# A change to a kernel

A Trainium2 kernel in raw Bass. Each change is traced through the code before it is run; then its result is given, and at the end why.

## The inputs

From the reference program:

~~~python
D_MODEL = 1024
BATCH = 1
SEQ = 512
DEPTH = 2
A_HEADS = 4
A_NOPE = 64
A_ROPE = 32
A_V = 64
Q_LORA = 192
KV_LORA = 128
ROPE_THETA = 10000.0
B_HEADS = 4
B_DIM = 64
DILATED_PATTERNS = ((128, 1), (512, 4), (2048, 16))
DIL_BLOCK = 128
C_HEADS = 4
C_DIM = 64
IDX_HEADS = 8
IDX_DIM = 32
IDX_TOPK_MAX = 256
D_HEADS = 4
D_QK = 32
D_V = 64
BRANCH_WIDTH = 256
MIX_WIDTH = 4 * BRANCH_WIDTH
NUM_BUCKETS = 32
MAX_DISTANCE = 2048
BIAS_HEADS = B_HEADS + C_HEADS + D_HEADS
Q_BLOCK = 128
NEG_INF = -1e30
EPS = 1e-6
SPLIT_SIZES = (
    Q_LORA, KV_LORA, A_ROPE, BRANCH_WIDTH,
    BRANCH_WIDTH, BRANCH_WIDTH, BRANCH_WIDTH, BRANCH_WIDTH,
    BRANCH_WIDTH, BRANCH_WIDTH, BRANCH_WIDTH, IDX_HEADS * IDX_DIM, IDX_DIM, IDX_HEADS, BRANCH_WIDTH,
    2 * D_HEADS * D_QK, 2 * D_HEADS * D_QK, D_HEADS * D_V, BRANCH_WIDTH,
)
IN_COLS = sum(SPLIT_SIZES)
kernel_name = "hybrid_mla_dilated_dsa_diff_parallel_heads"
_drawn_inputs = setup_inputs
def setup_inputs(seed: int = 0) -> dict:
    key = jax.random.key(seed)
    ks = jax.random.split(key, 12)
    nrm = jax.random.normal
    return {
        "x": nrm(ks[0], (BATCH, SEQ, D_MODEL), jnp.float32),
        "w_in": nrm(ks[1], (DEPTH, D_MODEL, IN_COLS), jnp.float32) * D_MODEL ** -0.5,
        "w_out": nrm(ks[2], (DEPTH, MIX_WIDTH, D_MODEL), jnp.float32) * MIX_WIDTH ** -0.5,
        "norm_pre": 1.0 + 0.05 * nrm(ks[3], (DEPTH, D_MODEL), jnp.float32),
        "norm_post": 1.0 + 0.05 * nrm(ks[4], (DEPTH, D_MODEL), jnp.float32),
        "mla_q_norm": 1.0 + 0.05 * nrm(ks[5], (DEPTH, Q_LORA), jnp.float32),
        "mla_kv_norm": 1.0 + 0.05 * nrm(ks[6], (DEPTH, KV_LORA), jnp.float32),
        "mla_w_uq": nrm(ks[7], (DEPTH, Q_LORA, A_HEADS * (A_NOPE + A_ROPE)), jnp.float32) * Q_LORA ** -0.5,
        "mla_w_ukv": nrm(ks[8], (DEPTH, KV_LORA, A_HEADS * (A_NOPE + A_V)), jnp.float32) * KV_LORA ** -0.5,
        "diff_lambda": 0.1 * nrm(ks[9], (DEPTH, 4, D_QK), jnp.float32),
        "diff_subln": 1.0 + 0.05 * nrm(ks[10], (DEPTH, D_V), jnp.float32),
        "rel_bias": 0.5 * nrm(ks[11], (NUM_BUCKETS, BIAS_HEADS), jnp.float32),
    }
def setup_inputs(seed=0):
    import zlib
    import numpy as np
    out = dict(_drawn_inputs(seed))
    spreads = {}
    factors = {'mla_q_norm': 3.823}
    for name, (base, spread) in spreads.items():
        noise = np.random.default_rng([zlib.crc32(name.encode()), seed]).standard_normal(out[name].shape)
        drawn = base * np.exp(spread * noise) if base else spread * noise
        out[name] = jnp.asarray(drawn.astype(out[name].dtype))
    for name, factor in factors.items():
        out[name] = (out[name] * factor).astype(out[name].dtype)
    return out
~~~

## The kernel

This version passes the check below. Parts that the changes do not touch are left out, as marked.

~~~python
from contextlib import ExitStack
import numpy as np
import concourse.bass as bass
from concourse import mybir
F32 = mybir.dt.float32
F32R = mybir.dt.float32r
ALU = mybir.AluOpType
ACT = mybir.ActivationFunctionType
AX_X = mybir.AxisListType.X
P = 128
DEPTH, SEQ, DM = 2, 512, 1024
NB = SEQ // P
KC = DM // P
HD = 64
HEADS = 4
A_QK, A_ROPE, QL, KVL = 96, 32, 192, 128
IDXH, DQK = 8, 32
TOPK = 128
NEG = -1e30
MARK = -3.0e38
EPS = 1e-6
BUCKETS = 32
A_LOADS = 11
TABLE_W = SEQ + P
OFF = {}
# ... lines 26 to 31 left out
IN_COLS = _at
GROUPS = [
# ... lines 34 to 50 left out
NGI = len(GROUPS)
NGO = 4
NG = NGI + NGO
GO_W = DM // NGO
GW = 264
GI = {g[0]: i for i, g in enumerate(GROUPS)}
WIDTH = [sum(w for _, w in g[1]) for g in GROUPS] + [GO_W] * NGO
SLOTS = 3
SEL_BLOCKS = (3, 2, 1)
N_CONSTS = 13
TOPK_ROUNDS = 3 * TOPK // 8
BRANCHES = "DBCA"
JOBS = [(b, h) for b in BRANCHES for h in range(HEADS)]
NJ = len(JOBS)
MAPS = [2 if b == "D" else 1 for b, _ in JOBS]
PV_JOBS = [(j, j + 1) for j in range(0, NJ, 2)]
PV_OF = {j: i for i, jobs in enumerate(PV_JOBS) for j in jobs}
NPV = len(PV_JOBS)
NPD = HEADS // 2
A_Q, A_KV = NPV, NPV + 1
WID = [P * (q + 1) for q in range(NB)]
POFF = [P * q * (q + 1) // 2 for q in range(NB)]
PACK = POFF[-1] + WID[-1]
TOFF = [sum(P * (NB - k) for k in range(kb)) for kb in range(NB)]
HEAD_UNITS = [("u", 0), ("u", 1), ("unit", "cv", 0), ("u", 2), ("unit", "cv", 1), ("u", 3), ("unit", "cv", 2),
              ("unit", "cv", 3)]
FIRST_START = [("hmean", 0), ("hnorm", 0), ("u", 0), ("hmean", 1), ("half", 0), ("hnorm", 1), ("hmean", 2), ("u", 1),
               ("unit", "cv", 0), ("hnorm", 2), ("hmean", 3), ("half", 1), ("u", 2), ("unit", "cv", 1), ("hnorm", 3),
               ("half", 2), ("u", 3), ("unit", "cv", 2), ("half", 3), ("unit", "cv", 3)]
NEXT_START = [
# ... lines 81 to 86 left out
SCHEDULE = """
# ... lines 88 to 112 left out
        step = tuple(int(w) if w.isdigit() else w for w in words)
# ... lines 114 to 119 left out
STEPS = layer_steps()
WIDE_ORDER = [s[1] for s in STEPS if s[0] == "wide"]
NWIDE = len(WIDE_ORDER)
def sequence():
    seq = [(0, s) for s in FIRST_START]
    for l in range(DEPTH):
        seq += [(l, s) for s in STEPS[len(HEAD_UNITS):]] + [(l, ("y01",))]
        for tb in range(NB):
            seq += [(l, ("y", tb))]
            for s in NEXT_START[tb] if l + 1 < DEPTH else [tb]:
                seq += [(l, ("hupdate", s)) if isinstance(s, int) else (l + 1, s)]
    return seq
SEQUENCE = sequence()
# ... lines 133 to 137 left out
        if step[1] in ("cv", "dv", "bv", "ckv"):
# ... lines 139 to 145 left out
def highs_of(step):
    if step[0] == "u":
        return [True, True]
    if step[0] == "unit":
        return [units_of(step) == ["dve"]]
    return [False] * len(units_of(step))
UNIT_AT, UNIT_READER, UNIT_HIGH, UNIT_TURNED = {}, [], [], []
for _s in STEPS:
    UNIT_AT[_s] = len(UNIT_READER)
# ... lines 155 to 157 left out
NU = len(UNIT_READER)
def emptied(n, who):
    full, rest = divmod(n + 1, NU)
    return full * UNIT_READER.count(who) + UNIT_READER[:rest].count(who)
def highs(n):
    full, rest = divmod(n + 1, NU)
    return full * UNIT_HIGH.count(True) + UNIT_HIGH[:rest].count(True)
ROOTS = [(l, s) for l, s in SEQUENCE if s[0] in ("hmean", "dsum", "aroot", "y")]
ROOT_AT = {r: i for i, r in enumerate(ROOTS)}
def y_count(l, c, tb):
    return l * NGO * NB + (c * NB + tb + 1 if c < 2 else 2 * NB + 2 * tb + c - 1)
NS_IDX = IDXH * (NB - 1)
NSJ = NB * sum(MAPS)
S_AT = [NB * sum(MAPS[:j]) for j in range(NJ + 1)]
NS = NS_IDX + NSJ
STACKED = [("qi", 0), ("qi", 1), ("dq", 0), ("dq", 1), ("dk", 0), ("dk", 1)]
STACK_DMAS = 3
STACK_AT = {("unit", "qi", 1): 0, ("unit", "dq", 0): 1, ("unit", "dq", 1): 2, ("unit", "dv", 3): 3,
            ("unit", "dk", 1): 4, ("unit", "gd", 0): 5}
MIX_ORDER = [6, 7, 2, 3, 4, 5, 0, 1]
EARLY = 4
def probs_buffers(j):
    return [2 * (j % 2), 2 * (j % 2) + 1] if JOBS[j][0] == "D" else [j % 4]
def last_user(j):
    mine = set(probs_buffers(j))
    for i in range(j - 1, -1, -1):
        if mine & set(probs_buffers(i)):
            return i
    return None
def group_ended_by(step):
    if step[0] != "unit":
        return None
    _, cols, token = GROUPS[GI[step[1]]]
    last = NB - 1 if token else (sum(w for _, w in cols) + P - 1) // P - 1
    return GI[step[1]] if step[2] == last else None
LOW_KS = 2
CONVERT_AFTER = {3: 3, 5: 5}
def convert_steps():
    at = {("u", 2): [1], ("unit", "cv", 3): [2], ("y01",): [NGI + 3], ("y", 0): [NG]}
    for g in range(3, NGI + 3):
        freed = next(i for i, s in enumerate(STEPS) if group_ended_by(s) == g - SLOTS)
        cost = 0
        for s in STEPS[freed + 1:]:
            cost += {"unit": 1 if s[0] == "unit" and GROUPS[GI[s[1]]][2] else 2, "pv": 1}.get(s[0], 0)
            if cost >= CONVERT_AFTER.get(g, 4):
                break
        at.setdefault(s, []).append(g)
    return at
CONVERT_AT = convert_steps()
LAST_UNIT = [UNIT_AT[s] for g in range(NGI) for s in STEPS if group_ended_by(s) == g]
def trunk(nc, x, w_in, w_out, norm_pre, norm_post, mla_q_norm, mla_kv_norm, mla_w_uq, mla_w_ukv,
          diff_lambda, diff_subln, rel_bias, onehot, headrows, rope_in, turn_kr_in, ident_in, out):
    lam_init = [0.8 - 0.6 * float(np.exp(-0.3 * l)) for l in range(DEPTH)]
    h_dram = nc.dram_tensor("h_dram", [SEQ, DM], F32, kind="Internal").ap()
    parts_dram = nc.dram_tensor("parts_dram", [2, P, 2, SEQ], F32, kind="Internal").ap()
    strips_dram = nc.dram_tensor("strips_dram", [13, P, SEQ], F32, kind="Internal").ap()
    asum_dram = nc.dram_tensor("asum_dram", [2, SEQ], F32, kind="Internal").ap()
    table_dram = nc.dram_tensor("table_dram", [13, TABLE_W], F32, kind="Internal").ap()
    with ExitStack() as ctx:
# ... lines 217 to 219 left out
        def room(name, nbytes):
            arena[name] = top[0]
            top[0] += (nbytes + 31) // 32 * 32
            assert top[0] <= nc.sbuf_usable_end, (name, top[0] - nc.sbuf_usable_end)
        def at(name, room_name, shape, dt, skip=0):
            return nc.alloc_sbuf_tensor_at(name, shape, dt, offset=arena[room_name] + skip)
        KB = 1024
# ... lines 227 to 253 left out
        uT = at("uT", "uT", [P, 2, KC, SEQ], F32R)
        mix = at("mix", "uT", [P, 2, KC, SEQ], F32R)
        gate = at("gate", "gate", [P, KC, SEQ], F32)
        probs = [at(f"probs{i}", f"probs{i}", [P, PACK], F32) for i in range(4)]
        turned = [at(f"turned{i}", f"turned{i}", [P, PACK], F32) for i in range(2)]
        values = [at(f"values{i}", f"values{i}", [P, NB, HEADS * HD], F32) for i in range(2)]
        hX = at("hX", "X", [P, NB, DM], F32)
        qidx = at("qidx", "X", [P, IDXH, SEQ], F32R)
        dqk = [at(f"dqk{c}", "YX"[c], [P, 2, 4, SEQ], F32R) for c in range(2)]
        cqk = at("cqk", "X", [P, 2, 2, 2, SEQ], F32R)
        bqk = at("bqk", "Y", [P, 2, 2, 2, SEQ], F32R)
        aqk = at("aqk", "Y", [P, 2, HEADS, SEQ], F32)
        yg = at("yg", "Y", [P, NB, DM], F32)
        staging = at("staging", "staging", [P, 2, 2, SEQ], F32R)
        dsq = at("dsq", "staging", [P, SEQ], F32)
        sq = at("sq", "sq", [P, 3, SEQ], F32)
        arow = at("arow", "sq", [P, SEQ], F32)
        ones = at("ones", "sq", [P, HD], F32, skip=6 * KB)
        select = at("select", "select", [P, PACK - P], F32)
        kidx = at("kidx", "kidx", [P, SEQ], F32R)
# ... lines 274 to 278 left out
        latkv_low = at("latkv_low", "latent", [P, SEQ], F32R, skip=4 * KB)
        latq_high = at("latq_high", "sq", [P, SEQ], F32R)
        lat_both = at("lat_both", "sq", [P, SEQ], F32R, skip=2 * KB)
        latkv_high = at("latkv_high", "sq", [P, SEQ], F32R, skip=4 * KB)
        wuq = at("wuq", "wuq", [P, 2, HEADS, P], F32)
        wuq_low = at("wuq_low", "wuq", [P, 2, HEADS, P], F32R)
        wuq_high = at("wuq_high", "staging", [P, 2, HEADS, P], F32R, skip=4 * KB)
        wukv = at("wukv", "wukv", [P, 2, HEADS * HD], F32)
        wukv_low = at("wukv_low", "wukv", [P, 2, HEADS * HD], F32R)
        wukv_high = at("wukv_high", "kidx", [P, 2, HEADS * HD], F32R)
        rope = at("rope", "rope", [P, SEQ], F32)
        rowq = at("rowq", "select", [P, SEQ], F32)
        rowkv = at("rowkv", "select", [P, SEQ], F32, skip=2 * KB)
        u = [at(f"u{i}", f"probs{i}", [P, DM], F32) for i in range(2)]
        waste = at("waste", "probs2", [P, DM], F32)
        gpre = at("gpre", "turned0", [P, DM], F32)
        grow = at("grow", "turned0", [1, DM], F32)
        ones_row = at("ones_row", "turned1", [1, P], F32)
        gpost = at("gpost", "turned1", [P, DM], F32)
# ... lines 298 to 304 left out
        def tiny(name, shape):
            n = (4 * int(np.prod(shape[1:])) + 31) // 32 * 32
            t = nc.alloc_sbuf_tensor_at(name, shape, F32, offset=tiny_at[0])
            tiny_at[0] += n
            assert tiny_at[0] <= top[0]
            return t
# ... lines 311 to 332 left out
        bank = ctx.enter_context(nc.psum_tensor("bank", [P, 8, 512], F32))
        WORK, SCORE, TURN, PV = 0, 2, 5, 7
        gspread = bank[:, TURN:TURN + 2, :].rearrange("p b c -> p (b c)")
        def unit_bank(n):
            l, i = divmod(n, NU)
            if UNIT_TURNED[i]:
                return SCORE + i % 2
            if i == NU - 1:
                return WORK + 1
            return WORK + (l * (NU - sum(UNIT_TURNED)) + i - sum(UNIT_TURNED[:i])) % 2
        def sem(name):
            return ctx.enter_context(nc.semaphore(name))
# ... lines 345 to 359 left out
        unit_ready, high_written = sem("unit_ready"), sem("high_written")
        emptied_by = {"act": sem("emptied_by_act"), "dve": sem("emptied_by_dve")}
        parts_stored = [sem(f"parts_stored{i}") for i in range(2)]
        stack_loaded = [sem(f"stack_loaded{i}") for i in range(len(STACKED))]
        scores_ready, relu_done, index_added = sem("scores_ready"), sem("relu_done"), sem("index_added")
        select_done, bias_ready = sem("select_done"), sem("bias_ready")
        shifted, exp_done, probs_ready = sem("shifted"), sem("exp_done"), sem("probs_ready")
        asum_stored, asum_loaded = sem("asum_stored"), sem("asum_loaded")
        inv_ready, wide_ready = sem("inv_ready"), sem("wide_ready")
        turn_ready, turn_emptied = sem("turn_ready"), sem("turn_emptied")
        pv_ready, pv_emptied = sem("pv_ready"), sem("pv_emptied")
        d_squared, lat_squared = sem("d_squared"), sem("lat_squared")
        row_ready = sem("row_ready")
        lat_high, lat_split = sem("lat_high"), sem("lat_split")
        mix_high, mix_low = sem("mix_high"), sem("mix_low")
        y_ready, y_squared, y_emptied = sem("y_ready"), sem("y_squared"), sem("y_emptied")
        wa_high, wa_split = sem("wa_high"), sem("wa_split")
        vector_step, lam_exp = sem("vector_step"), sem("lam_exp")
        out_stored = sem("out_stored")
        def wait_unit_emptied(eng, n):
            who = UNIT_READER[n % NU]
            eng.wait_ge(emptied_by[who], emptied(n, who))
        def wait_w_loaded(eng, g):
            eng.wait_ge(w_loaded[g % SLOTS], 16 * sum(len(GROUPS[i % NG][1]) if i % NG < NGI else 1
                                                      for i in range(g % SLOTS, g + 1, SLOTS)))
        def wait_w_used(eng, g):
            l, i = divmod(g, NG)
            if i < NGI:
                eng.wait_ge(unit_ready, l * NU + LAST_UNIT[i] + 1)
            else:
                eng.wait_ge(y_ready, y_count(l, i - NGI, NB - 1))
        def jobs_scored(l, j):
            return l * NSJ + S_AT[j + 1]
        def gate_of(i):
            br, h = JOBS[PV_JOBS[i][0]]
            return 2 * "ABCD".index(br) + h // 2
        def wait_gated(eng, l, k):
            if k >= 6:
                wait_unit_emptied(eng, l * NU + UNIT_AT[("spread", k - 6)])
            else:
                j = {2: 5, 3: 7, 4: 9, 5: 11, 0: 13, 1: 15}[k]
                eng.wait_ge(pv_emptied, l * NPV + PV_OF[j] + 1)
# ... lines 402 to 404 left out
        def _(sp):
# ... lines 406 to 423 left out
            def spread(row, n):
                return bass.AP(tensor=row.tensor, offset=row.offset, ap=[[0, P], [1, n]])
# ... lines 426 to 455 left out
            STRIP_ROW = {"B": 0, "C": 4, "D": 8}
            def spread_rows(a, b):
                shifts = bass.AP(tensor=table_dram.tensor, offset=table_dram.offset + a * TABLE_W + P - 1,
                                 ap=[[TABLE_W, b - a], [-1, P], [1, SEQ]])
                sp.dma_start(strips_dram[a:b], shifts).then_inc(strips_stored, 16)
            def load_strip(dst, row):
                return sp.dma_start(dst, strips_dram[row])
            for l, step in SEQUENCE:
# ... lines 464 to 473 left out
                if step in STACK_AT:
# ... lines 475 to 478 left out
                    if c == 1 and name != "qi":
                        sp.wait_ge(scores_ready, l * NS + NS_IDX // (2 if name == "dq" else 1))
                    sp.wait_ge(parts_stored[s % 2], 16 * (3 * l + s // 2 + 1))
                    for r, part in enumerate((0, 1, 0) if name == "dk" else (0, 0, 1)):
                        rows = slice(DQK * r, DQK * (r + 1))
                        dst = qidx[rows, 4 * c:4 * c + 4, :] if name == "qi" else dqk[c][rows, int(name == "dk"), :, :]
                        src = parts_dram[s % 2, :, part, :].rearrange("(m p) t -> p m t", p=DQK)
                        sp.dma_start(dst.bitcast(F32), src).then_inc(stack_loaded[s], 16)
                g = group_ended_by(step)
                if g is not None:
                    load_group(l * NG + g + SLOTS)
                if step[0] == "unit" and step[1:] in STACKED:
                    s = STACKED.index(step[1:])
                    wait_unit_emptied(sp, l * NU + UNIT_AT[step])
                    before = 6 * l + s - 2
                    if before >= 0:
                        sp.wait_ge(stack_loaded[before % 6], 16 * STACK_DMAS * (before // 6 + 1))
                    sp.dma_start(parts_dram[s % 2], staging[:, s % 2].bitcast(F32)).then_inc(parts_stored[s % 2], 16)
                if step == ("idx", 0):
                    for h in range(HEADS):
                        if l > 0:
                            sp.wait_ge(shifted, jobs_scored(l - 1, 8 + h))
                        load_strip(strips[:, h, :], STRIP_ROW["D"] + h).then_inc(strips_loaded[h], 16)
                if step[0] == "norm" and JOBS[step[1]][0] in "DB":
                    j = step[1]
                    h = JOBS[j][1]
                    sp.wait_ge(shifted, jobs_scored(l, j))
                    if l == 0 and j == 0:
# ... lines 507 to 509 left out
                if step == ("norm", 3):
                    hr = A_ROPE // 2
                    for chunk, to, first, n in ((0, 0, 0, P), (1, 0, P, HD), (1, HD, P, HD)):
                        rows = mla_w_uq[l, first:first + n, :].rearrange("p (h d) -> p h d", h=HEADS)
                        dst = wuq[to:to + n, chunk, :, :]
                        sp.dma_start(dst[:, :, 0:A_QK], rows).then_inc(a_loaded, 16)
                        sp.dma_start(dst[:, :, A_QK:A_QK + hr], rows[:, :, A_QK - hr:A_QK]).then_inc(a_loaded, 16)
                        sp.dma_start(dst[:, :, A_QK + hr:P], rows[:, :, HD:HD + hr]).then_inc(a_loaded, 16)
                    pairs = mla_w_ukv[l].rearrange("p (h t d) -> p t h d", h=HEADS, t=2)
                    for t in range(2):
# ... lines 520 to 578 left out
            def root(r):
                pool.wait_ge(means_ready, r + 1)
                n = 1 if ROOTS[r][1][0] in ("y", "hmean") else 8
                nc.gpsimd.tensor_tensor(roots[:, r, 0:n], means[:, r % 2, 0:n], minus_half[:, 0:n], ALU.pow
                                        ).then_inc(roots_ready, 1)
# ... lines 584 to 602 left out
        def _(act):
            relus = [0]
            def high(g):
                if g >= DEPTH * NG:
                    return
                wait_w_loaded(act, g)
                w = WIDTH[g % NG]
                for half in range(2):
                    ks = slice(4 * half, 4 * half + 4)
                    nc.scalar.activation(w_high[:, g % SLOTS, ks, 0:w], w_raw[:, g % SLOTS, ks, 0:w], ACT.Copy
                                         ).then_inc(w_high_done, 1)
            squared = {squares_summed: 0, y_squared: 0}
            def waste_free(done):
                for what, n in squared.items():
                    if n:
                        act.wait_ge(what, n)
                squared[done] += 1
            def square_h(l, tb):
                waste_free(squares_summed)
                if l == 0:
                    act.wait_ge(h_loaded[tb], 16)
                else:
                    act.wait_ge(h_updated, (l - 1) * NB + tb + 1)
                nc.scalar.activation(waste[:], hX[:, tb, :], ACT.Square, accum_out=sumsq[:, tb:tb + 1]
                                     ).then_inc(squares_summed, 1)
            def square_y(l, tb, half):
                waste_free(y_squared)
                act.wait_ge(y_ready, y_count(l, 2 * half + 1, tb))
                nc.scalar.activation(waste[:, 0:512], bank[:, 2 * tb + half, :], ACT.Square,
                                     accum_out=ysq[:, tb, half:half + 1]).then_inc(y_squared, 1)
            def high_u(l, tb):
                for half in range(2):
                    n = l * NU + UNIT_AT[("u", tb)] + half
                    act.wait_ge(unit_ready, n + 1)
                    nc.scalar.activation(uT[:, 0, 4 * half:4 * half + 4, tb * P:(tb + 1) * P],
                                         bank[:, unit_bank(n), :].rearrange("p (k t) -> p k t", k=4),
                                         ACT.Copy).then_inc(high_written, 1)
            for l, step in SEQUENCE:
# ... lines 641 to 655 left out
                if kind == "unit":
# ... lines 657 to 660 left out
                    if step[1:] in STACKED:
                        s = STACKED.index(step[1:])
                        if s >= 2:
                            act.wait_ge(parts_stored[s % 2], 16 * (3 * l + s // 2))
                    if name in ("bv",):
                        act.wait_ge(pv_ready, l * NPV + NPD)
                    if name in ("bq", "bk"):
                        act.wait_ge(scores_ready, l * NS + NS_IDX + S_AT[2])
                    if name in ("cqq", "ck"):
                        act.wait_ge(scores_ready, l * NS + NS_IDX + S_AT[4])
                    act.wait_ge(unit_ready, n + 1)
                    if name in ("cv", "dv", "bv"):
                        v = values[1] if name == "cv" else values[0]
                        if name == "cv":
                            nc.scalar.activation(wi[:, c, :], b[:, 256:264], ACT.Copy)
                        nc.scalar.activation(v[:, c, :], b[:, 0:256], ACT.Copy).then_inc(emptied_by["act"], 1)
                    elif step[1:] == ("cq", 0):
                        nc.scalar.activation(latq[:, 0, :], b, ACT.Copy).then_inc(emptied_by["act"], 1)
                    elif step[1:] == ("cq", 1):
                        nc.scalar.activation(latq[0:HD, 1, :], b[0:HD, :], ACT.Copy)
                        nc.scalar.activation(kidx[64:96, :], b[96:128, :], ACT.Copy)
                        nc.scalar.activation(kidx[0:32, :], b[96:128, :], ACT.Copy).then_inc(high_written, 1)
                    elif name == "ckv":
                        nc.scalar.activation(latkv[:], b, ACT.Copy).then_inc(emptied_by["act"], 1)
                    elif name[0] == "g":
                        k = 2 * "abcd".index(name[1]) + c
                        nc.scalar.activation(gate[:, k, :], b, ACT.Tanh, scale=0.5).then_inc(high_written, 1)
                    else:
                        if step[1:] in STACKED:
                            dst = staging[:, STACKED.index(step[1:]) % 2, 0, :]
                        else:
                            qk = cqk if name[0] == "c" else bqk
                            dst = qk[:, int(name[1] == "k"), 0, c, :]
                        nc.scalar.activation(dst, b, ACT.Copy, scale=scale).then_inc(high_written, 1)
                if kind not in ("y01", "y"):
                    for g in CONVERT_AT.get(step, ()):
                        high(l * NG + g)
                if kind == "idx":
                    for q in SEL_BLOCKS:
                        n = l * NS + step[1] * 3 + SEL_BLOCKS.index(q)
                        act.wait_ge(scores_ready, n + 1)
                        if relus[0] >= 4:
                            act.wait_ge(index_added, relus[0] - 3)
# ... lines 704 to 706 left out
                if kind == "scores":
                    j = step[1]
                    for i in range(step[2], step[3]):
                        m, q = divmod(i, NB)
                        act.wait_ge(shifted, l * NSJ + S_AT[j] + i + 1)
                        pr = probs[probs_buffers(j)[m]][:, POFF[q]:POFF[q] + WID[q]]
                        nc.scalar.activation(pr, pr, ACT.Exp, bias=negmax[:, j % 4, m, q:q + 1], scale=-1.0,
# ... lines 714 to 734 left out
                if kind == "wide":
# ... lines 736 to 740 left out
                    if i >= A_Q:
                        r = ROOT_AT[l, ("aroot",)]
                        act.wait_ge(roots_ready, r + 1)
                        nc.scalar.activation(wide[at % 2][:].rearrange("p q h d -> p q (h d)"),
                                             roots[:, r, NB * (i - A_Q):NB * (i - A_Q + 1)].unsqueeze(2)
                                             .to_broadcast([P, NB, P]), ACT.Copy).then_inc(wide_ready, 1)
                        continue
                    j = PV_JOBS[i][0]
                    if i < NPD:
                        r = ROOT_AT[l, ("dsum", i)]
                        act.wait_ge(roots_ready, r + 1)
                        nc.scalar.activation(wide[at % 2][:].rearrange("p q h d -> p (q h) d"),
                                             roots[:, r, :].unsqueeze(2).to_broadcast([P, 2 * NB, HD]),
                                             ACT.Copy).then_inc(wide_ready, 1)
                        continue
                    act.wait_ge(inv_ready, l * (NJ - HEADS) + j - HEADS + 2)
                    nc.scalar.activation(wide[at % 2][:].rearrange("p q h d -> p h q d"),
                                         inv[:, j % 4:j % 4 + 2, 0, :].unsqueeze(3).to_broadcast([P, 2, NB, HD]),
                                         ACT.Copy).then_inc(wide_ready, 1)
                if kind == "squares_a":
                    if l > 0:
                        act.wait_ge(asum_stored, 32 * l)
                    wait_unit_emptied(act, l * NU + UNIT_AT[("unit", "ckv", 0)])
                    nc.scalar.activation(sq[:, 0, :], latq[:, 0, :], ACT.Square)
                    nc.scalar.activation(sq[0:64, 1, :], latq[0:64, 1, :], ACT.Square)
                    nc.scalar.activation(sq[:, 2, :], latkv[:], ACT.Square).then_inc(lat_squared, 1)
                if kind == "asums":
                    n = l * NU + UNIT_AT[step]
                    act.wait_ge(unit_ready, n + 1)
                    nc.scalar.activation(arow[:], bank[:, unit_bank(n), :], ACT.Copy).then_inc(emptied_by["act"], 1)
                if kind == "aweights":
                    act.wait_ge(a_loaded, 16 * A_LOADS * (l + 1))
                    act.wait_ge(scores_ready, l * NS + NS_IDX + S_AT[HEADS])
                    for chunk in range(2):
                        nc.scalar.activation(wuq_high[:, chunk], wuq[:, chunk], ACT.Copy,
                                             scale=gq[:, l, chunk:chunk + 1]).then_inc(wa_high, 1)
                    nc.scalar.activation(wukv_high[:], wukv[:], ACT.Copy, scale=gkv[:, l:l + 1]).then_inc(wa_high, 1)
                if kind == "asplit":
                    act.wait_ge(asum_stored, 32 * (l + 1))
                    nc.scalar.activation(latq_high[:], latq[:, 0, :], ACT.Copy).then_inc(lat_high, 1)
                    nc.scalar.activation(lat_both[0:HD, :], latq[0:HD, 1, :], ACT.Copy).then_inc(lat_high, 1)
                    nc.scalar.activation(latkv_high[:], latkv[:], ACT.Copy).then_inc(lat_high, 1)
                if kind == "akr":
                    n = l * NU + UNIT_AT[step]
                    act.wait_ge(scores_ready, l * NS + NS_IDX + S_AT[2 * HEADS])
                    act.wait_ge(unit_ready, n + 1)
                    for half in range(2):
                        ins = nc.scalar.activation(aqk[HD:P, 1, 2 * half:2 * half + 2, :],
# ... lines 789 to 791 left out
                if step == ("spread", A_KV):
                    n = l * NU + UNIT_AT[step]
                    act.wait_ge(bias_ready, HEADS * (l + 1))
                    act.wait_ge(unit_ready, n + 1)
                    nc.scalar.activation(rowkv[:], bank[:, unit_bank(n), :], ACT.Copy).then_inc(emptied_by["act"], 1)
                if kind == "av":
                    i = step[1]
                    n = l * NU + UNIT_AT[step]
                    r = ROOT_AT[l, ("aroot",)]
                    act.wait_ge(pv_ready, l * NPV + PV_OF[7] + 1)
                    act.wait_ge(unit_ready, n + 1)
                    for half in range(2):
                        tb = 2 * i + half
# ... lines 805 to 820 left out
        def _(dve):
            steps = [0]
            def after(ins):
                steps[0] += 1
                ins.then_inc(vector_step, 1)
                dve.wait_ge(vector_step, steps[0])
            relus = [0]
            def mean_h(l, tb):
                r = ROOT_AT[l, ("hmean", tb)]
                dve.wait_ge(squares_summed, l * NB + tb + 1)
                if r >= 2:
                    dve.wait_ge(roots_ready, r - 1)
                nc.vector.tensor_scalar(means[:, r % 2, 0:1], sumsq[:, tb:tb + 1], 1.0 / DM, EPS, ALU.mult, ALU.add
                                        ).then_inc(means_ready, 1)
# ... lines 835 to 848 left out
            def low_u(l, tb):
                for half in range(2):
                    n = l * NU + UNIT_AT[("u", tb)] + half
                    dve.wait_ge(high_written, highs(n))
                    ks, ts = slice(4 * half, 4 * half + 4), slice(tb * P, (tb + 1) * P)
                    nc.vector.tensor_tensor(uT[:, 1, ks, ts], bank[:, unit_bank(n), :].rearrange("p (k t) -> p k t", k=4),
                                            uT[:, 0, ks, ts].bitcast(F32), ALU.subtract).then_inc(emptied_by["dve"], 1)
# ... lines 856 to 859 left out
            def lambda_dots():
                pair = lamin[:].rearrange("p l (e t) d -> p l e t d", t=2)
                after(nc.vector.tensor_tensor(lampr[:], pair[:, :, :, 0, :], pair[:, :, :, 1, :], ALU.mult))
                nc.vector.tensor_reduce(lamdot[:], lampr[:], AX_X, ALU.add).then_inc(lam_dots, 1)
            def lambdas():
                dve.wait_ge(lam_exp, 1)
                after(nc.vector.tensor_tensor(neglam[:], lamdot[:, :, 1], lamdot[:, :, 0], ALU.subtract))
                for l in range(DEPTH):
                    after(nc.vector.tensor_scalar(neglam[:, l:l + 1], neglam[:, l:l + 1], -lam_init[l], None, ALU.add))
                    after(nc.vector.tensor_scalar(subln[:, l:l + 1], subln[:, l:l + 1], 0.5 * (1.0 - lam_init[l]), None,
                                                  ALU.mult))
                after(nc.vector.tensor_scalar(gq[:], gq[:], A_QK ** -0.5, None, ALU.mult))
            def select_round(r):
                q = SEL_BLOCKS[r // 16]
                row = select[:, POFF[q] - P:POFF[q] - P + WID[q]]
                after(nc.vector.max(best[:], row))
                after(nc.vector.match_replace(row, best[:], row, MARK))
# ... lines 877 to 894 left out
            for l, step in SEQUENCE:
# ... lines 896 to 918 left out
                if kind == "unit" and UNIT_READER[UNIT_AT[step]] == "dve":
# ... lines 920 to 922 left out
                    scale = {"qi": 1 / 16, "dq": DQK ** -0.5, "cqq": HD ** -0.5, "bq": HD ** -0.5}.get(name, 1.0)
                    dve.wait_ge(high_written, highs(n))
                    if name == "cq":
                        for part in range(2):
                            nc.vector.tensor_tensor(latq[HD + 32 * part:HD + 32 * (part + 1), 1, :], b[64:96, :],
                                                    rope[32 * part:32 * (part + 1), :], ALU.mult)
                        ins = nc.vector.tensor_tensor(kidx[32:64, :], b[96:128, :], kidx[0:32, :].bitcast(F32),
                                                      ALU.subtract)
                    elif name[0] == "g":
                        k = 2 * "abcd".index(name[1]) + c
                        ins = nc.vector.scalar_tensor_tensor(gate[:, k, :], gate[:, k, :], 1.0, b, ALU.add, ALU.mult)
                    else:
                        if step[1:] in STACKED:
                            s = STACKED.index(step[1:])
                            hi, lo = staging[:, s % 2, 0, :], staging[:, s % 2, 1, :]
                        else:
                            qk = cqk if name[0] == "c" else bqk
                            hi, lo = (qk[:, int(name[1] == "k"), part, c, :] for part in range(2))
                        ins = nc.vector.scalar_tensor_tensor(lo, b, scale, hi.bitcast(F32), ALU.mult, ALU.subtract)
                    ins.then_inc(emptied_by["dve"], 1)
                if kind == "idx":
                    h = step[1]
                    for q in SEL_BLOCKS:
                        row = select[:, POFF[q] - P:POFF[q] - P + WID[q]]
                        if h == 0:
                            dve.wait_ge(mask_loaded, 16)
                            wait_unit_emptied(dve, l * NU + UNIT_AT[("unit", "cv", NB - 1)])
                        before = mask[:, SEQ - WID[q]:SEQ] if h == 0 else row
# ... lines 951 to 953 left out
                        nc.vector.scalar_tensor_tensor(row, probs[relus[0] % 4][:, 0:WID[q]], wi[:, q, h:h + 1],
                                                       before, ALU.mult, ALU.add).then_inc(index_added, 1)
                        relus[0] += 1
                if kind == "topk":
# ... lines 958 to 964 left out
                if kind == "scores":
                    j = step[1]
                    br, h = JOBS[j]
                    if br != "A":
                        dve.wait_ge(strips_loaded[h], 16 * (3 * l + BRANCHES.index(br) + 1))
                    if br == "C":
                        dve.wait_ge(bias_ready, l * HEADS + h + 1)
# ... lines 972 to 1091 left out
        def _(pe):
            def work_bank(n):
                before = n - 1
                while before >= 0 and unit_bank(before) != unit_bank(n):
                    before -= 1
                if before >= 0:
                    wait_unit_emptied(pe, before)
                return bank[:, unit_bank(n), :]
            def score_bank(l, i):
                n = l * NS + i
                if n >= 3:
                    ll, ii = divmod(n - 3, NS)
                    if ii < NS_IDX:
                        pe.wait_ge(relu_done, ll * NS_IDX + ii + 1)
                    else:
                        pe.wait_ge(shifted, ll * NSJ + ii - NS_IDX + 1)
                return bank[:, SCORE + n % 3, :]
            def turn_in(l, tb):
                n = l * NU + UNIT_AT[("u", tb)]
                pe.wait_ge(u_ready, l * NB + tb + 1)
                if l > 0 and tb == 0:
                    pe.wait_ge(y_emptied, (l - 1) * NB + 2)
                for half in range(2):
                    b = work_bank(n + half)
                    for k in range(4):
                        c = (4 * half + k) * P
                        ins = nc.tensor.transpose(b[:, k * P:(k + 1) * P], u[tb % 2][:, c:c + P], ident[:])
                    ins.then_inc(unit_ready, 1)
            def three(out_ap, lh, ll, rh, rl, start, stop):
                nc.tensor.matmul(out_ap, lh, rh, start=start, stop=False)
                nc.tensor.matmul(out_ap, lh, rl, start=False, stop=False)
                return nc.tensor.matmul(out_ap, ll, rh, start=False, stop=stop)
# ... lines 1124 to 1144 left out
            for l, step in SEQUENCE:
# ... lines 1146 to 1169 left out
                if kind == "unit":
# ... lines 1171 to 1179 left out
                    for k in range(4 if name == "cv" else 0, KC):
# ... lines 1181 to 1184 left out
                        else:
                            cs = slice(c * P, (c + 1) * P)
                            ins = three(b, w_high[:, s, k, cs], w_low[:, s, k, cs], uT[:, 0, k, :], uT[:, 1, k, :],
                                        k == 0, k == KC - 1)
                    ins.then_inc(unit_ready, 1)
                if kind == "idx":
                    h = step[1]
# ... lines 1192 to 1199 left out
                    for i, q in enumerate(SEL_BLOCKS):
                        b = score_bank(l, h * 3 + i)
                        nc.tensor.matmul(b[:, 0:WID[q]], qidx[0:96, h, q * P:(q + 1) * P], kidx[0:96, 0:WID[q]],
                                         start=True, stop=True).then_inc(scores_ready, 1)
                if kind == "scores":
                    j = step[1]
                    br, h = JOBS[j]
                    if step[2] == 0 and br == "D" and h % 2 == 0:
                        for s in (2 + h // 2, 4 + h // 2):
                            pe.wait_ge(stack_loaded[s], 16 * STACK_DMAS * (l + 1))
                    if br in "CB" and h == 0:
                        wait_unit_emptied(pe, l * NU + UNIT_AT[("unit", "ck" if br == "C" else "bk", 1)])
                    if br == "A" and h == 0:
                        wait_unit_emptied(pe, l * NU + UNIT_AT[("akr",)])
                    if br == "A" and step[2] == 0:
                        wait_unit_emptied(pe, l * NU + UNIT_AT[("ak", h // 2)])
                        wait_unit_emptied(pe, l * NU + UNIT_AT[("aq", h)])
                    for i in range(step[2], step[3]):
                        m, q = divmod(i, NB)
                        b = score_bank(l, NS_IDX + S_AT[j] + i)[:, 0:WID[q]]
                        qs, ks = slice(q * P, (q + 1) * P), slice(0, WID[q])
                        if br == "D":
                            st = dqk[h // 2]
                            pair = 2 * (h % 2) + m
                            ins = nc.tensor.matmul(b, st[0:96, 0, pair, qs], st[0:96, 1, pair, ks],
                                                   start=True, stop=True)
                        elif br == "A":
                            ins = nc.tensor.matmul(b, aqk[:, 0, h, qs], aqk[:, 1, h, ks],
                                                   start=True, stop=True)
                        else:
                            qk = cqk if br == "C" else bqk
                            rows = slice(HD * (h % 2), HD * (h % 2) + HD)
                            ins = three(b, qk[rows, 0, 0, h // 2, qs], qk[rows, 0, 1, h // 2, qs],
                                        qk[rows, 1, 0, h // 2, ks], qk[rows, 1, 1, h // 2, ks], True, True)
                        ins.then_inc(scores_ready, 1)
                if kind == "turn":
                    j, kb = step[1:]
                    jj = l * NJ + j
                    if kb == 0:
                        if JOBS[j][0] == "D":
                            pe.wait_ge(probs_ready, l * HEADS + j + 1)
                        if j == 0 and l > 0:
                            pe.wait_ge(y_emptied, l * NB)
# ... lines 1243 to 1246 left out
                    for q in range(kb, NB):
                        if kb == 0 and JOBS[j][0] != "D":
                            pe.wait_ge(exp_done, l * NSJ + S_AT[j] + q + 1)
                        ins = nc.tensor.transpose(bank[:, TURN + t % 2, (q - kb) * P:(q - kb + 1) * P],
                                                  buf[:, POFF[q] + kb * P:POFF[q] + (kb + 1) * P], ident[:])
# ... lines 1252 to 1343 left out
_INS = ["x", "w_in", "w_out", "norm_pre", "norm_post", "mla_q_norm", "mla_kv_norm", "mla_w_uq", "mla_w_ukv",
        "diff_lambda", "diff_subln", "rel_bias"]
def bucket_of(n):
    exact = BUCKETS // 2
    nf = np.maximum(n, exact).astype(np.float32)
    large = exact + (np.log(nf / np.float32(exact)) / np.float32(np.log(2048 / exact))
                     * np.float32(BUCKETS - exact)).astype(np.int32)
    return np.where(n < exact, n, np.minimum(large, BUCKETS - 1))
# ... lines 1352 to 1376 left out
def kernel(**inputs):
# ... lines 1378 to 1381 left out
    for name, a in [(n, inputs[n]) for n in _INS] + list(constants().items()):
        a = np.ascontiguousarray(a)
        arrays[f"in_{name}"] = a
        args.append(nc.dram_tensor(f"in_{name}", a.shape, mybir.dt.from_np(a.dtype), kind="ExternalInput").ap())
    args.append(nc.dram_tensor("out_h", (1, SEQ, DM), F32, kind="ExternalOutput").ap())
# ... lines 1387 to 1390 left out
~~~

## The check

Each version is built for the chip and then run in the instruction-level simulator with its race detector on. The run must end, and the outputs must be finite and agree with the reference within bounds. A version can fail by a data race, a semaphore race, a deadlock, NaN or inf, wrong values, a read of memory that it has not written, or a refusal by the build. The simulator fills memory that was never written with NaN and refuses most reads of bytes that still belong to an earlier tile.

## Change 1, to the kernel above

~~~diff
--- before.py
+++ after.py
@@ -260,8 +260,10 @@
         hX = at("hX", "X", [P, NB, DM], F32)
         qidx = at("qidx", "X", [P, IDXH, SEQ], F32R)
         dqk = [at(f"dqk{c}", "YX"[c], [P, 2, 4, SEQ], F32R) for c in range(2)]
-        cqk = at("cqk", "X", [P, 2, 2, 2, SEQ], F32R)
-        bqk = at("bqk", "Y", [P, 2, 2, 2, SEQ], F32R)
+        cqq, ckk = (at(n, "X", [P, HEADS, SEQ], F32R, skip=8 * KB * i) for i, n in enumerate(("cqq", "ckk")))
+        bqq, bkk = (at(n, "Y", [P, HEADS, SEQ], F32R, skip=8 * KB * i) for i, n in enumerate(("bqq", "bkk")))
+        bqlow = [at(f"bqlow{c}", "staging", [P, SEQ], F32R, skip=4 * KB + 2 * KB * c) for c in range(2)]
+        cqlow = [at("cqlow0", "staging", [P, SEQ], F32R, skip=2 * KB), at("cqlow1", "kidx", [P, SEQ], F32R)]
         aqk = at("aqk", "Y", [P, 2, HEADS, SEQ], F32)
         yg = at("yg", "Y", [P, NB, DM], F32)
         staging = at("staging", "staging", [P, 2, 2, SEQ], F32R)
@@ -285,7 +287,7 @@
         wuq_high = at("wuq_high", "staging", [P, 2, HEADS, P], F32R, skip=4 * KB)
         wukv = at("wukv", "wukv", [P, 2, HEADS * HD], F32)
         wukv_low = at("wukv_low", "wukv", [P, 2, HEADS * HD], F32R)
-        wukv_high = at("wukv_high", "kidx", [P, 2, HEADS * HD], F32R)
+        wukv_high = at("wukv_high", "staging", [P, 2, HEADS * HD], F32R)
         rope = at("rope", "rope", [P, SEQ], F32)
         rowq = at("rowq", "select", [P, SEQ], F32)
         rowkv = at("rowkv", "select", [P, SEQ], F32, skip=2 * KB)
@@ -368,6 +370,7 @@
         inv_ready, wide_ready = sem("inv_ready"), sem("wide_ready")
         turn_ready, turn_emptied = sem("turn_ready"), sem("turn_emptied")
         pv_ready, pv_emptied = sem("pv_ready"), sem("pv_emptied")
+        twin_loaded = {(n, c): sem(f"{n}_twin_loaded{c}") for n in "BC" for c in range(2)}
         d_squared, lat_squared = sem("d_squared"), sem("lat_squared")
         row_ready = sem("row_ready")
         lat_high, lat_split = sem("lat_high"), sem("lat_split")
@@ -494,6 +497,14 @@
                     if before >= 0:
                         sp.wait_ge(stack_loaded[before % 6], 16 * STACK_DMAS * (before // 6 + 1))
                     sp.dma_start(parts_dram[s % 2], staging[:, s % 2].bitcast(F32)).then_inc(parts_stored[s % 2], 16)
+                if step[0] == "unit" and step[1] in ("bq", "cqq"):
+                    c = step[2]
+                    qq = bqq if step[1] == "bq" else cqq
+                    sp.wait_ge(high_written, highs(l * NU + UNIT_AT[step]))
+                    for half in range(2):
+                        own, other = (slice(HD * i, HD * (i + 1)) for i in (half, 1 - half))
+                        sp.dma_start(qq[other, 2 * c + half, :].bitcast(F32), qq[own, 2 * c + half, :].bitcast(F32)
+                                     ).then_inc(twin_loaded[step[1][0].upper(), c], 16)
                 if step == ("idx", 0):
                     for h in range(HEADS):
                         if l > 0:
@@ -688,10 +699,13 @@
                     else:
                         if step[1:] in STACKED:
                             dst = staging[:, STACKED.index(step[1:]) % 2, 0, :]
+                            nc.scalar.activation(dst, b, ACT.Copy, scale=scale).then_inc(high_written, 1)
                         else:
-                            qk = cqk if name[0] == "c" else bqk
-                            dst = qk[:, int(name[1] == "k"), 0, c, :]
-                        nc.scalar.activation(dst, b, ACT.Copy, scale=scale).then_inc(high_written, 1)
+                            both = {"cqq": cqq, "ck": ckk, "bq": bqq, "bk": bkk}[name]
+                            for half in range(2):
+                                rows = slice(HD * half, HD * (half + 1))
+                                ins = nc.scalar.activation(both[rows, 2 * c + half, :], b[rows, :], ACT.Copy, scale=scale)
+                            ins.then_inc(high_written, 1)
                 if kind not in ("y01", "y"):
                     for g in CONVERT_AT.get(step, ()):
                         high(l * NG + g)
@@ -770,7 +784,8 @@
                     nc.scalar.activation(arow[:], bank[:, unit_bank(n), :], ACT.Copy).then_inc(emptied_by["act"], 1)
                 if kind == "aweights":
                     act.wait_ge(a_loaded, 16 * A_LOADS * (l + 1))
-                    act.wait_ge(scores_ready, l * NS + NS_IDX + S_AT[HEADS])
+                    act.wait_ge(scores_ready, l * NS + NS_IDX + S_AT[2 * HEADS])
+                    act.wait_ge(unit_ready, l * NU + UNIT_AT[("dsum", 1)] + 1)
                     for chunk in range(2):
                         nc.scalar.activation(wuq_high[:, chunk], wuq[:, chunk], ACT.Copy,
                                              scale=gq[:, l, chunk:chunk + 1]).then_inc(wa_high, 1)
@@ -934,11 +949,22 @@
                     else:
                         if step[1:] in STACKED:
                             s = STACKED.index(step[1:])
-                            hi, lo = staging[:, s % 2, 0, :], staging[:, s % 2, 1, :]
+                            ins = nc.vector.scalar_tensor_tensor(staging[:, s % 2, 1, :], b, scale,
+                                                                 staging[:, s % 2, 0, :].bitcast(F32),
+                                                                 ALU.mult, ALU.subtract)
                         else:
-                            qk = cqk if name[0] == "c" else bqk
-                            hi, lo = (qk[:, int(name[1] == "k"), part, c, :] for part in range(2))
-                        ins = nc.vector.scalar_tensor_tensor(lo, b, scale, hi.bitcast(F32), ALU.mult, ALU.subtract)
+                            if name == "bq":
+                                dve.wait_ge(parts_stored[1], 16 * 3 * (l + 1))
+                            for half in range(2):
+                                rows = slice(HD * half, HD * (half + 1))
+                                if name in ("ck", "bk"):
+                                    both = (ckk if name == "ck" else bkk)[:, 2 * c + half, :]
+                                    hi, lo = both[rows, :], both[HD * (1 - half):HD * (2 - half), :]
+                                else:
+                                    hi = (cqq if name == "cqq" else bqq)[rows, 2 * c + half, :]
+                                    lo = (cqlow if name == "cqq" else bqlow)[c][rows, :]
+                                ins = nc.vector.scalar_tensor_tensor(lo, b[rows, :], scale, hi.bitcast(F32),
+                                                                     ALU.mult, ALU.subtract)
                     ins.then_inc(emptied_by["dve"], 1)
                 if kind == "idx":
                     h = step[1]
@@ -1207,6 +1233,8 @@
                     if step[2] == 0 and br == "D" and h % 2 == 0:
                         for s in (2 + h // 2, 4 + h // 2):
                             pe.wait_ge(stack_loaded[s], 16 * STACK_DMAS * (l + 1))
+                    if br in "CB" and step[2] == 0:
+                        pe.wait_ge(twin_loaded[br, h // 2], 32 * (l + 1))
                     if br in "CB" and h == 0:
                         wait_unit_emptied(pe, l * NU + UNIT_AT[("unit", "ck" if br == "C" else "bk", 1)])
                     if br == "A" and h == 0:
@@ -1227,10 +1255,10 @@
                             ins = nc.tensor.matmul(b, aqk[:, 0, h, qs], aqk[:, 1, h, ks],
                                                    start=True, stop=True)
                         else:
-                            qk = cqk if br == "C" else bqk
+                            qq, kk, low = (cqq, ckk, cqlow) if br == "C" else (bqq, bkk, bqlow)
                             rows = slice(HD * (h % 2), HD * (h % 2) + HD)
-                            ins = three(b, qk[rows, 0, 0, h // 2, qs], qk[rows, 0, 1, h // 2, qs],
-                                        qk[rows, 1, 0, h // 2, ks], qk[rows, 1, 1, h // 2, ks], True, True)
+                            nc.tensor.matmul(b, qq[:, h, qs], kk[:, h, ks], start=True, stop=False)
+                            ins = nc.tensor.matmul(b, low[h // 2][rows, qs], kk[rows, h, ks], start=False, stop=True)
                         ins.then_inc(scores_ready, 1)
                 if kind == "turn":
                     j, kb = step[1:]
~~~

### Trace

**1. The hunks in diff order.**
- Tensors: `cqk`, `bqk` become `cqq`/`ckk` in room X and `bqq`/`bkk` in room Y. The low parts of q are `bqlow` (staging bytes 4096-8191), `cqlow[0]` (staging 2048-4095) and `cqlow[1]` (room kidx).
- `wukv_high` moves from kidx to staging bytes 0-2047.
- Four semaphores `twin_loaded`.
- SP: two SBUF-to-SBUF DMAs per bq/cqq unit.
- ACT: each high part is written as two 64-row halves; `aweights` gets a later score wait and a `unit_ready` wait.
- DVE: low parts are written as two halves, with a `parts_stored[1]` wait for bq.
- PE: a `twin_loaded` wait, and two matmuls in place of three.

**2. Sizes.** HEADS * SEQ * 4 = 8192 bytes, so `cqq` is X 0-8191 and `ckk` X 8192-16383. The old `cqk` took 8 * 2048 = 16384 in the same room, and Y is alike. `staging` is 8192 bytes. `wukv_high` is 2 * 256 * 4 = 2048, `wuq_high` 4096 at skip 4096. `kidx` is [P, SEQ], 2048 bytes, as is `cqlow1`. No room grows.

**3. Is the product still the same?** Head h = 2c + half has rows 64*half onward. For h = 1: ACT writes `bqq[64:128, 1]`, the DMA copies it to `bqq[0:64, 1]`, ACT writes `bkk[64:128, 1]` = k high, and DVE writes `bkk[0:64, 1]` = k low. The 128-row matmul gives qh·kh + qh·kl. The second uses `bqlow[0][64:128]` and `kk[64:128, 1]`, giving ql·kh. Head 2 has c = 1, half 0, rows 0:64, `low[1]`. Those are the three terms of `three`. The first has `start=True`, the second `start=False`, over equal columns, so the second adds. WID is at most 512, one bank.

**4. Are the operands legal?** The DVE instruction reads b (PSUM) and hi (SBUF), both starting at the same partition, 0 or 64, with one PSUM input and one SBUF input. For `ck` and `bk` its output starts at the other half; the passing code already shifts output partitions in the `cq` branch. The DMAs move fp32 to fp32 over 64 partitions, with the partition in dim 0. The second matmul has both operands on rows 0:64 or 64:128. Could it collide with the 128-row matmul in one bank? The Trainium skill's TensorE page says matmuls start and complete in program order, and the PSUM page reports collisions for row tiles of one tiling mode. The 128-row matmul occupies every row group, so it leaves no disjoint row tile to run beside it.

**5. Who orders the twin DMAs?** SP waits `high_written >= highs(n)`. The increment sits on the second ACT half; ACT is strict FIFO, and `wi` then `v` in the cv branch already uses one increment for two writes. The DMA's source is therefore written. Its destination held `dqk[0]` for B; ACT waited `scores_ready` for S_AT[2] = 16 first, and PE had waited the stack loads behind those scores. For C, ACT waited S_AT[4] = 32, after `dqk[1]` and `qidx` are read. SP inherits both. DVE reads the same own rows at the same time, which is read with read. This is closed by the ACT waits.

**6. Twin counts.** Two DMAs give 32 per layer and (branch, c). PE waits 32 at l = 0 and 64 at l = 1, at every job whose `step[2] == 0`. Heads 0 and 1 use c = 0, heads 2 and 3 use c = 1. The full total is demanded, so no partial count satisfies it. The layer 1 DMAs follow layer 1 units, which PE issues after the layer 0 waits. Later writers (`aqk` in Y behind S_AT[8] scores, hX in X later) come behind PE reads that waited on the twins.

**7. `bqlow` against staging slot 1.** Units s = 1, 3, 5 store slot 1 three times per layer. DVE waits 48 at l = 0 and 96 at l = 1: the last store has read the slot. Could that store sit behind SP's own bq step? The store belongs to the dk step 1, which the D work precedes B with; the exact SCHEDULE lines are left out. The next layer's ACT write of slot 1 follows a unit that PE issues after B's scores.

**8. `cqlow0` against slot 0.** There is no new `parts_stored[0]` wait. Does the dk 0 store still read bytes 2048-4095? DVE waits for the cqq high, which waits 32 D scores; PE waited `stack_loaded[4]`, whose DMAs followed `parts_stored[0] >= 16*(3l+3)`. The chain orders it. `dsq` occupies only 0-2047.

**9. `cqlow1` over kidx.** The last kidx reader is the idx matmul, counted below NS_IDX, so the same 32-score wait covers it. `wukv_high` has left the room. Next layer, ACT writes kidx only after a PE unit that follows C's scores.

**10. `wukv_high` and `wuq_high`.** Bytes 0-2047 were `dsq`; PE reads it in the dsum units, and the new wait needs `dsum 1` complete. Bytes 4096-8191 are `bqlow`; its last reader is job 7, and S_AT[8] = 48 covers it. Both conflicts have a wait. `cqlow0` at 2048-4095 touches neither, so C need not be finished.

**11. Can the stronger ACT waits hang?** If `aweights` stood before job 7's scores or `dsum 1` in SEQUENCE, ACT would block while B needs its exps. SCHEDULE is left out. Printed lines show only that its loads are issued at `norm 3`. Nothing printed shows a cycle, nor excludes one.

**12. Can SP's wait hang?** SP waits for a high of the same step. ACT needs PE scores and loads from earlier steps, and every engine walks the same SEQUENCE. `load_group` is issued before this wait in the step. No back edge appears.

**13. Missing wait for q low?** PE waits for `ck`/`bk` 1 to be emptied, a cumulative DVE count. It covers the q units if those stand earlier, as the old layout's low parts also required; GROUPS lines are left out. `low` in the PE body is assigned before use in its own branch.

**14. Weighing.** All aliases found have an ordering chain, the arithmetic is unchanged, and bytes fit. The riskiest new access is `wukv_high` over `dsq`, closed by `act.wait_ge(unit_ready, l * NU + UNIT_AT[("dsum", 1)] + 1)`. The remaining doubt is a hang at `aweights`, dependent on the unseen schedule. The expected result is a pass.

Verdict before the run: it passes the check (chance of passing: 79 in 100).

### Result

The version passed the check.

## Why change 1 passed

A near version failed with a semaphore race:

~~~text
SemaphoreRace: PE (I-4729) waits for semaphore $164 b_twin_loaded >= 32, which can be met by SP (I-245) (incremented it to 16), SP (I-246) (incremented it to 32) and also by SP (I-250) (incremented it to 48), SP (I-251) (incremented it to 64): on hardware the wait may pass after either.
~~~

From that version to this one:

~~~diff
--- before.py
+++ after.py
@@ -371,5 +371,5 @@
         turn_ready, turn_emptied = sem("turn_ready"), sem("turn_emptied")
         pv_ready, pv_emptied = sem("pv_ready"), sem("pv_emptied")
-        twin_loaded = {"b": sem("b_twin_loaded"), "c": sem("c_twin_loaded")}
+        twin_loaded = {(n, c): sem(f"{n}_twin_loaded{c}") for n in "BC" for c in range(2)}
         d_squared, lat_squared = sem("d_squared"), sem("lat_squared")
         row_ready = sem("row_ready")
@@ -505,5 +505,5 @@
                         own, other = (slice(HD * i, HD * (i + 1)) for i in (half, 1 - half))
                         sp.dma_start(qq[other, 2 * c + half, :].bitcast(F32), qq[own, 2 * c + half, :].bitcast(F32)
-                                     ).then_inc(twin_loaded[step[1][0]], 16)
+                                     ).then_inc(twin_loaded[step[1][0].upper(), c], 16)
                 if step == ("idx", 0):
                     for h in range(HEADS):
@@ -1235,5 +1235,5 @@
                             pe.wait_ge(stack_loaded[s], 16 * STACK_DMAS * (l + 1))
                     if br in "CB" and step[2] == 0:
-                        pe.wait_ge(twin_loaded[br.lower()], 16 * (4 * l + (2 if h < 2 else 4)))
+                        pe.wait_ge(twin_loaded[br, h // 2], 32 * (l + 1))
                     if br in "CB" and h == 0:
                         wait_unit_emptied(pe, l * NU + UNIT_AT[("unit", "ck" if br == "C" else "bk", 1)])
~~~

The easiest place to break was the pair of twin copies per branch and `c`. In the near version all four copies of a branch in a layer raised one semaphore, and PE waited for 32 before head 0 and 64 before head 2. SP issues the copies for `c` = 1 without any wait on the copies for `c` = 0. The message says so: the wait on `b_twin_loaded >= 32` "can be met by" I-245 and I-246, "and also by" I-250 and I-251. PE could then read `bqq[other, 0]` before its twin had landed.

The passing version gives each `(br, c)` its own semaphore, raised by just two copies of 16 per layer, and PE waits `pe.wait_ge(twin_loaded[br, h // 2], 32 * (l + 1))`. At l = 0 the value 32 is every increment issued so far. The copies of layer 1 come only after PE work that follows this wait, so no other increment can stand in.

The deciding rule is in the message and in the Trainium skill's page on DMA: two DMAs in flight that share a semaphore can fill each other's count. The page adds that each DMA's increments come one by one from up to 16 engines, so only a full total proves landing.

The trace in hindsight. The forecast was right. Step 6 decided it: per `(br, c)` semaphore, 32 then 64, "The full total is demanded, so no partial count satisfies it." It did not name the shared semaphore as the hazard avoided, but its reason is the right one. Step 7 and step 13 rest partly on left-out SCHEDULE and GROUPS lines, and step 11 left a possible hang at `aweights` open; the pass settles that the build and simulator meet no such hang, and that the aliases in staging and kidx raise no race there. Step 4's claim that the 128-row matmul cannot run beside the 64-row one is an inference from the page on row tiles; a simulator pass does not settle it for a chip.

To carry over. When a change adds several DMAs that raise a semaphore, check for each wait which DMAs on that semaphore its value does not count; if one of them is ordered neither after the wait nor after the increments that the wait counts, give it such an order, let the wait's value count it too, or give it its own semaphore.
